# A change to a kernel

A Trainium2 kernel in Tile. Each change is traced through the code before it is run; then its result is given, and at the end why.

## The inputs

From the reference program:

~~~python
D_MODEL = 1024
BATCH = 1
SEQ = 512
DEPTH = 2
CHUNK = 64
N_MIXERS = 2
MLSTM_HEADS = 4
MLSTM_DK = 128
MLSTM_DV = 256
CONV_W = 4
POOL_WINDOWS = (2, 4, 8, 16)
POOL_GROUPS = 4
POOL_GW = D_MODEL // POOL_GROUPS
MEM_LEN = 256
XATTN_HEADS = 4
XATTN_HD = D_MODEL // XATTN_HEADS
D_FF = 4 * D_MODEL
N_A = (DEPTH + 1) // 2
N_B = DEPTH // 2
ALPHA = (2 * DEPTH) ** 0.25
BETA = (8 * DEPTH) ** -0.25
LN_EPS = 1e-5
kernel_name = "hybrid_mlstm_pool_memxattn_trunk"
_drawn_inputs = setup_inputs
def setup_inputs(seed: int = 0) -> dict:
    key = jax.random.key(seed)
    ks = jax.random.split(key, 20)
    H = MLSTM_HEADS
    nqk, nv = 2 * H * MLSTM_DK, H * MLSTM_DV
    p_in = nqk + nv + D_MODEL + 2 * H
    nrm = jax.random.normal
    f_bias = jnp.linspace(3.0, 6.0, H, dtype=jnp.float32)
    gate_b = jnp.concatenate([0.1 * nrm(ks[3], (N_A, H)),
                              f_bias[None, :] + 0.1 * nrm(ks[4], (N_A, H))], axis=-1)
    return {
        "x": nrm(ks[0], (BATCH, SEQ, D_MODEL), jnp.float32),
        "mem": nrm(ks[1], (BATCH, MEM_LEN, D_MODEL), jnp.float32),
        "mlstm_w_in": nrm(ks[2], (N_A, D_MODEL, p_in), jnp.float32) * D_MODEL ** -0.5,
        "mlstm_gate_b": gate_b,
        "mlstm_conv_w": nrm(ks[5], (N_A, CONV_W, nqk), jnp.float32) * CONV_W ** -0.5,
        "mlstm_norm_g": 1.0 + 0.02 * nrm(ks[6], (N_A, nv), jnp.float32),
        "mlstm_w_out": nrm(ks[7], (N_A, nv, D_MODEL), jnp.float32) * (nv ** -0.5) * BETA,
        "pool_w": nrm(ks[8], (N_B, POOL_GROUPS, POOL_GW, POOL_GW), jnp.float32) * (POOL_GW ** -0.5) * BETA,
        "pool_scale": 1.0 + 0.02 * nrm(ks[9], (N_B, D_MODEL), jnp.float32),
        "mem_w_kv": nrm(ks[10], (D_MODEL, 2 * D_MODEL), jnp.float32) * D_MODEL ** -0.5,
        "xattn_wq": nrm(ks[11], (DEPTH, D_MODEL, D_MODEL), jnp.float32) * D_MODEL ** -0.5,
        "xattn_wo": nrm(ks[12], (DEPTH, D_MODEL, D_MODEL), jnp.float32) * (D_MODEL ** -0.5) * BETA,
        "mlp_w1": nrm(ks[13], (DEPTH, D_MODEL, D_FF), jnp.float32) * D_MODEL ** -0.5,
        "mlp_b1": 0.01 * nrm(ks[14], (DEPTH, D_FF), jnp.float32),
        "mlp_w2": nrm(ks[15], (DEPTH, D_FF, D_MODEL), jnp.float32) * (D_FF ** -0.5) * BETA,
        "mlp_b2": 0.01 * nrm(ks[16], (DEPTH, D_MODEL), jnp.float32),
        "ln_g": 1.0 + 0.02 * nrm(ks[17], (DEPTH, 3, D_MODEL), jnp.float32),
        "ln_b": 0.02 * nrm(ks[18], (DEPTH, 3, D_MODEL), jnp.float32),
    }
def setup_inputs(seed=0):
    import zlib
    import numpy as np
    out = dict(_drawn_inputs(seed))
    spreads = {}
    factors = {'mlstm_norm_g': 26.603, 'pool_scale': 25.277, 'mlp_b1': 8.0, 'mlp_b2': 6.289}
    for name, (base, spread) in spreads.items():
        noise = np.random.default_rng([zlib.crc32(name.encode()), seed]).standard_normal(out[name].shape)
        drawn = base * np.exp(spread * noise) if base else spread * noise
        out[name] = __import__('jax').numpy.asarray(drawn.astype(out[name].dtype))
    for name, factor in factors.items():
        out[name] = (out[name] * factor).astype(out[name].dtype)
    return out
~~~

## The kernel

This version passes the check below. Lines that stand in the diff are not repeated here, as marked.

~~~python
import math
from contextlib import ExitStack
import numpy as np
import concourse.bass as bass
import concourse.tile as tile
from concourse import mybir
from concourse._compat import with_exitstack
F32 = mybir.dt.float32
F32R = mybir.dt.float32r
AF = mybir.ActivationFunctionType
ALU = mybir.AluOpType
AX = mybir.AxisListType
P = 128
D = 1024
S = 512
NT = S // P
KC = D // P
M = 256
H = 4
DK = 128
DV = 256
DEPTH = 2
DFF = 4096
ALPHA = (2 * DEPTH) ** 0.25
EPS = 1e-5
WINDOWS = (2, 4, 8, 16)
BAND = P + 16
SEG = [S - P * s for s in range(NT)]
OFF = [sum(SEG[:s]) for s in range(NT)]
WU = 1024
def f32(ap):
    return ap.bitcast(F32)
@with_exitstack
def trunk(ctx: ExitStack, tc: tile.TileContext, a: dict, out: bass.AP):
    nc = tc.nc
    V, A, G, T = nc.vector, nc.scalar, nc.gpsimd, nc.tensor
# ... lines 37 to 48 stand in the diff
    st_p = pool("st", 3)
    acc_p = pool("acc", 4, space=bass.MemoryType.PSUM)
    tmp_p = pool("tmp", 2, space=bass.MemoryType.PSUM)
    aux_p = pool("aux", 2, space=bass.MemoryType.PSUM)
    def ld(dst, src):
        nc.sync.dma_start(dst, src)
    def const_tile(name, shape, key=None, dt=F32):
# ... lines 56 to 75 stand in the diff
    def m_unit(src):
        h, l = unit(src)
        return h.rearrange("p (k m) -> p k m", m=P), l.rearrange("p (k m) -> p k m", m=P)
    def h_units(src):
        us = [unit(src[q]) for q in range(4)]
# ... lines 81 to 187 stand in the diff
    wgh = wgt[:, 0 : KC * 36].rearrange("p (k m) -> p k m", m=36)
# ... lines 189 to 219 stand in the diff
    fa, fe = ga[fs, 0:512], ga[fs, 512:1024]
    m_r, gs_r = gb[0:4, 0:512], gb[0:4, 512:1024]
    V.tensor_scalar(i_r, pg[0:4], gateb[0:4], None, op0=ALU.add)
    A.activation(fa, pg[fs], AF.Abs, bias=gateb[fs], scale=1.0)
    A.activation(fe, fa, AF.Exp, scale=-1.0)
    A.activation(fe, fe, AF.Ln, bias=one_t[fs], scale=1.0)
    V.tensor_scalar(fa, pg[fs], gateb[fs], 0.0, op0=ALU.add, op1=ALU.min)
# ... lines 227 to 308 stand in the diff
            T.matmul(pb[:, :n], sel[:, h], rseg[s], start=True, stop=True)
            gc = gcol[:, s, h : h + 1]
            V.tensor_scalar(w[:, o : o + P], pb[:, :P], gc, None, op0=ALU.add)
            G.affine_select(w[:, o : o + P], w[:, o : o + P], pattern=[[1, P]], compare_op=ALU.is_ge, fill=-1e30, base=0, channel_multiplier=-1)
            A.activation(w[:, o : o + P], w[:, o : o + P], AF.Exp)
# ... lines 314 to 324 stand in the diff
        pn = []
        for t in range(NT):
            pa = acc_p.tile([P, 512], F32, tag="acc", name=f"pa{h}{t}")
# ... lines 328 to 334 stand in the diff
        V.scalar_tensor_tensor(rd, den, -1.0, den, ALU.mult, ALU.max)
        V.tensor_tensor(rd, rd, emcol[:, :, h], ALU.max)
        V.reciprocal(rd, rd)
        c1 = st_p.tile([P, NT], F32, tag="c1", name=f"c1{h}")
        V.tensor_tensor(c1, ssq, rd, ALU.mult)
        V.tensor_tensor(c1, c1, rd, ALU.mult)
        A.activation(c1, c1, AF.Sqrt, bias=eps_t, scale=1.0 / DV)
        V.reciprocal(c1, c1)
        V.tensor_tensor(c1, c1, rd, ALU.mult)
# ... lines 344 to 500 stand in the diff
        k, n = w.shape
        return c(w.reshape(k // P, P, n // P, P).transpose(2, 1, 0, 3)).reshape(n // P, P, -1)
    def half(w):
        k, n = w.shape
        return c(w.reshape(4, 2, P, n // 512, 512).transpose(3, 0, 2, 1, 4)).reshape(n // 512, 4, P, 1024)
    x, mem = inp["x"][0], inp["mem"][0]
    w_in = inp["mlstm_w_in"][0]
    wg = np.zeros((D, 36), w_in.dtype)
    wg[:, 0:4] = w_in[:, 3072:3076]
    wg[:, 32:36] = w_in[:, 3076:3080]
    gb = np.zeros((36, 1), w_in.dtype)
    gb[0:4, 0] = inp["mlstm_gate_b"][0, 0:4]
    gb[32:36, 0] = inp["mlstm_gate_b"][0, 4:8]
    sel = np.zeros((36, H, P), np.float32)
    for h in range(H):
        sel[h, h] = 1.0
        sel[32 + h, h] = 1.0
    band = np.zeros((P, 2, 4, BAND), np.float32)
    for w, win in enumerate(WINDOWS):
        for s in range(P):
            for t in range(s, min(s + win, BAND)):
                band[s, 0, w, t] = np.float32(1.0) / np.float32(min(t + 1, win))
                band[s, 1, w, t] = np.float32(1.0 / win)
            band[s, :, w, s] -= np.float32(1.0)
    w1, w2 = inp["mlp_w1"], inp["mlp_w2"]
    return {
        "ident": np.eye(P, dtype=np.float32),
        "sel": sel,
        "band": band,
        "xT": c(x.T.reshape(KC, P, S).transpose(1, 0, 2)),
        "x": c(x.reshape(NT, P, D).transpose(1, 0, 2)),
        "memT": c(mem.T.reshape(KC, P, M).transpose(1, 0, 2)),
        "w_qk": feat(w_in[:, :1024]),
        "w_v": half(w_in[:, 1024:2048]),
        "w_o": half(w_in[:, 2048:3072]),
        "wg": c(wg.reshape(KC, P, 36).transpose(1, 0, 2)),
        "gateb": gb,
        "convw": c(inp["mlstm_conv_w"][0].reshape(4, KC, P).transpose(2, 1, 0)),
        "normg": c(inp["mlstm_norm_g"][0].reshape(KC, P).T),
        "w_out": half(inp["mlstm_w_out"][0]),
        "w_pool": c(inp["pool_w"][0].reshape(2, 2, 2, P, 256).transpose(0, 3, 1, 2, 4)).reshape(2, P, 1024),
        "pool_scale": c(inp["pool_scale"]),
        "w_k": feat(inp["mem_w_kv"][:, :D]),
        "w_kvv": half(inp["mem_w_kv"][:, D:]),
        "w_q": np.stack([feat(w) for w in inp["xattn_wq"]]),
        "w_ao": np.stack([half(w) for w in inp["xattn_wo"]]),
        "w1": np.stack([feat(w) for w in w1]),
        "b1": c(inp["mlp_b1"].reshape(DEPTH, DFF // P, P).transpose(2, 0, 1)),
        "w2": np.stack([np.stack([half(w[q * D : (q + 1) * D]) for q in range(4)]) for w in w2]),
        "b2": c(inp["mlp_b2"]),
        "ln_g": c(inp["ln_g"]),
        "ln_b": c(inp["ln_b"]),
    }
def kernel(**inputs):
    import concourse.bacc as _bacc
    from concourse.bass_utils import run_bass_kernel_spmd as _run
    nc = _bacc.Bacc("TRN2", target_bir_lowering=False, num_devices=1, dynamic_dma_scratch_size=1024)
    data = _layout({k: np.asarray(v) for k, v in inputs.items()})
    arrays, aps = {}, {}
    for name, v in data.items():
        v = np.ascontiguousarray(v)
        arrays[f"in_{name}"] = v
        aps[name] = nc.dram_tensor(f"in_{name}", v.shape, mybir.dt.from_np(v.dtype), kind="ExternalInput").ap()
    out = nc.dram_tensor("out_0", (S, D), F32, kind="ExternalOutput").ap()
    with tile.TileContext(nc) as tc:
        trunk(tc, aps, out)
    r = _run(nc, [arrays], core_ids=[0])
    return r.results[0]["out_0"].reshape(1, S, D)
~~~

## The check

Each version is built for the chip and then run in the instruction-level simulator with its race detector on. The run must end, and the outputs must be finite and agree with the reference within bounds. A version can fail by a data race, a semaphore race, a deadlock, NaN or inf, wrong values, a read of memory that it has not written, or a refusal by the build. The simulator fills memory that was never written with NaN and refuses most reads of bytes that still belong to an earlier tile. Tile gives a tile its slot at its first write; tiles of one tag take their slots in the order in which the code first writes them, while other ready work may be reordered; a deadlock over slots is found when the kernel is built.

## Change 1, to the kernel above

~~~diff
--- before.py
+++ after.py
@@ -37,12 +37,12 @@
     def pool(name, bufs, **kw):
         return ctx.enter_context(tc.tile_pool(name=name, bufs=bufs, **kw))
     const = pool("const", 1)
-    act_p = pool("act", 4)
-    wh_p = pool("wh", 6)
-    wl_p = pool("wl", 6)
+    act_p = pool("act", 8)
+    wh_p = pool("wh", 5)
+    wl_p = pool("wl", 5)
     raw_p = pool("raw", 3)
     vkv_p = pool("vkv", 8)
-    t5_p = pool("t5", 4)
+    t5_p = pool("t5", 6)
     t2_p = pool("t2", 5)
     xs_p = pool("xs", 5)
     lnp_p = pool("lnp", 1)
@@ -56,20 +56,30 @@
         t = const.tile(shape, dt, name=name)
         ld(t, a[key or name])
         return t
-    def act(name):
-        return act_p.tile([P, KC, S], F32R, tag="act", name=name)
+    class Act:
+        def __init__(self, name):
+            self.t = []
+            for q in range(2):
+                self.t.append([act_p.tile([P, 4, S], F32R, tag="act", name=f"{name}{q}{p}") for p in "hl"])
+        def half(self, q, cols=slice(None)):
+            return self.t[q][0][:, :, cols], self.t[q][1][:, :, cols]
+        def k(self, k, cols=slice(None)):
+            return self.t[k // 4][0][:, k % 4, cols], self.t[k // 4][1][:, k % 4, cols]
     def t5(name, dt=F32):
         return t5_p.tile([P, 1280], dt, tag="t5", name=name)
     def t2(name, n=512, dt=F32):
         return t2_p.tile([P, 516], dt, tag="t2", name=name)[:, :n]
     n_units = [0]
-    def unit(src):
+    def unit(src, tags=None):
         n = n_units[0]
         n_units[0] += 1
         r = raw_p.tile([P, WU], F32, tag="raw", name=f"raw{n}")
         ld(r, src)
-        h = wh_p.tile([P, WU], F32R, tag="wh", name=f"wh{n}")
-        l = wl_p.tile([P, WU], F32R, tag="wl", name=f"wl{n}")
+        if tags is None:
+            h = wh_p.tile([P, WU], F32R, tag="wh", name=f"wh{n}")
+            l = wl_p.tile([P, WU], F32R, tag="wl", name=f"wl{n}")
+        else:
+            h, l = t5(f"wh{n}", F32R)[:, :WU], t5(f"wl{n}", F32R)[:, :WU]
         A.copy(h, r)
         V.tensor_tensor(l, r, f32(h), ALU.subtract)
         return h, l
@@ -81,107 +91,102 @@
         hs = [u[0].rearrange("p (k m) -> p k m", m=512) for u in us]
         ls = [u[1].rearrange("p (k m) -> p k m", m=512) for u in us]
         return [(hs[k // 2][:, k % 2], ls[k // 2][:, k % 2]) for k in range(KC)]
-    def mm3(out_, lh, ll, rh, rl, start, stop):
-        T.matmul(out_, lh, rh, start=start, stop=False)
-        T.matmul(out_, lh, rl, start=False, stop=False)
-        T.matmul(out_, ll, rh, start=False, stop=stop)
-    def split_psum(dh, dl, ps, scale=None):
+    def mm3(out_, l, r, start, stop):
+        T.matmul(out_, l[0], r[0], start=start, stop=False)
+        T.matmul(out_, l[0], r[1], start=False, stop=False)
+        T.matmul(out_, l[1], r[0], start=False, stop=stop)
+    def split_psum(d, ps, scale=None):
+        dh, dl = d
         if scale is None:
             A.copy(dh, ps)
             V.tensor_tensor(dl, ps, f32(dh), ALU.subtract)
         else:
             A.activation(dh, ps, AF.Copy, scale=scale)
             V.scalar_tensor_tensor(dl, ps, scale, f32(dh), ALU.mult, ALU.subtract)
-    ident = const_tile("ident", [P, P])
+    def tok(t):
+        return slice(t * P, (t + 1) * P)
+    def hf_cols(hf):
+        return slice(hf * 512, (hf + 1) * 512)
+    ln_tiles = {}
+    def ln_load(i, j, alloc=None):
+        gb = []
+        for z in "gb":
+            row = []
+            for hf in range(2):
+                if alloc is None:
+                    w = lnp_p.tile([P, 512], F32, tag=f"{z}{hf}", name=f"{z}{i}{j}{hf}")
+                else:
+                    w = alloc(f"{z}{i}{j}{hf}")
+                ld(w, a[f"ln_{z}"][i, j : j + 1, hf_cols(hf)].broadcast_to([P, 512]))
+                row.append(w)
+            gb.append(row)
+        ln_tiles[(i, j)] = gb
+    class LN:
+        def __init__(self, i, j):
+            self.id = f"{i}{j}"
+            self.g, self.b = ln_tiles[(i, j)]
+            self.st = [st_p.tile([P, 2, 6], F32, tag="st", name=f"st{i}{j}{t}", bufs=8) for t in range(NT)]
+        def stat(self, t, hf, x):
+            V.bn_stats(self.st[t][:, hf], x[:, hf_cols(hf)])
+        def finish(self, t, x):
+            n = f"{self.id}{t}"
+            mv = st_p.tile([P, 2], F32, tag="mv", name=f"mv{n}")
+            V.bn_aggr(mv, self.st[t].rearrange("p a b -> p (a b)"))
+            rs = st_p.tile([P, 1], F32, tag="rs", name=f"rs{n}")
+            A.activation(rs, mv[:, 1:2], AF.Sqrt, bias=eps_t, scale=1.0)
+            rr = st_p.tile([P, 1], F32, tag="rr", name=f"rr{n}")
+            V.reciprocal(rr, rs)
+            for hf in range(2):
+                y = x[:, hf_cols(hf)]
+                V.scalar_tensor_tensor(y, y, mv[:, 0:1], self.g[hf], ALU.subtract, ALU.mult)
+                V.scalar_tensor_tensor(y, y, rr, self.b[hf], ALU.mult, ALU.add)
+    def transpose_split(x, t, dst):
+        for q in range(2):
+            ps = tmp_p.tile([P, 512], F32, tag="tmp", name=f"tr{t}{q}")
+            for c in range(4):
+                T.transpose(ps[:, c * P : (c + 1) * P], x[:, (4 * q + c) * P : (4 * q + c + 1) * P], ident)
+            split_psum(dst.half(q, tok(t)), ps.rearrange("p (c t) -> p c t", t=P))
+    def token_proj(name, y, w, t, space=None):
+        ps = acc_p.tile([P, 512], F32, tag="acc", name=name)
+        for k in range(KC):
+            mm3(ps, y.k(k, tok(t)), w[k], start=k == 0, stop=k == KC - 1)
+        return ps
+    def out_proj(name, y, src, x, ln, dst):
+        for hf in range(2):
+            w = h_units(src[hf])
+            for t in range(NT):
+                ps = token_proj(f"{name}{hf}{t}", y, w, t)
+                xs = x[t][:, hf_cols(hf)]
+                V.scalar_tensor_tensor(xs, xs, ALPHA, ps, ALU.mult, ALU.add)
+                ln.stat(t, hf, x[t])
+                if hf == 1:
+                    ln.finish(t, x[t])
+                    transpose_split(x[t], t, dst)
+    def feat_first(name, n, srcs, x, evac):
+        us = [m_unit(srcs(i)) for i in range(n)]
+        ps = [acc_p.tile([P, 512], F32, tag="acc", name=f"{name}{i}") for i in range(n)]
+        for hf in range(2):
+            cs = slice(hf * 256, hf * 256 + 256)
+            for i in range(n):
+                for k in range(KC):
+                    mm3(ps[i][:, cs], (us[i][0][:, k], us[i][1][:, k]), x.k(k, cs), start=k == 0, stop=k == KC - 1)
+        for i in range(n):
+            evac(i, ps[i])
+    def feat_tile(name, src, x, pool_, tag):
+        u = m_unit(src)
+        ps = pool_.tile([P, 512], F32, tag=tag, name=name)
+        for k in range(KC):
+            mm3(ps, (u[0][:, k], u[1][:, k]), x.k(k), start=k == 0, stop=k == KC - 1)
+        return ps
+    zero = t2("zero", 512, F32R)
+    G.memset(f32(zero), 0.0)
+    warm = tmp_p.tile([P, 512], F32, tag="tmp", name="warm")
+    for n in range(9):
+        T.matmul(warm, zero[:, :P], zero, start=True, stop=True)
     eps_t = const.tile([P, 1], F32, name="eps_t")
     V.memset(eps_t, EPS)
     one_t = const.tile([P, 1], F32, name="one_t")
     V.memset(one_t, 1.0)
-    ln_tiles = {}
-    def ln_load(i, j):
-        g = lnp_p.tile([P, D], F32, tag="g", name=f"g{i}{j}")
-        b = lnp_p.tile([P, D], F32, tag="b", name=f"b{i}{j}")
-        ld(g, a["ln_g"][i, j : j + 1, :].broadcast_to([P, D]))
-        ld(b, a["ln_b"][i, j : j + 1, :].broadcast_to([P, D]))
-        ln_tiles[(i, j)] = (g, b)
-    class LN:
-        def __init__(self, i, j, x):
-            self.i, self.j, self.x = i, j, x
-            self.g, self.b = ln_tiles[(i, j)]
-            self.st = [st_p.tile([P, 2, 6], F32, tag="st", name=f"st{i}{j}{t}", bufs=5) for t in range(NT)]
-        def stat(self, t, hf):
-            V.bn_stats(self.st[t][:, hf], self.x[t][:, hf * 512 : (hf + 1) * 512])
-        def finish(self, t):
-            i, j = self.i, self.j
-            mv = st_p.tile([P, 2], F32, tag="mv", name=f"mv{i}{j}{t}")
-            V.bn_aggr(mv, self.st[t].rearrange("p a b -> p (a b)"))
-            rs = st_p.tile([P, 1], F32, tag="rs", name=f"rs{i}{j}{t}")
-            A.activation(rs, mv[:, 1:2], AF.Sqrt, bias=eps_t, scale=1.0)
-            rr = st_p.tile([P, 1], F32, tag="rr", name=f"rr{i}{j}{t}")
-            V.reciprocal(rr, rs)
-            y = self.x[t]
-            V.scalar_tensor_tensor(y, y, mv[:, 0:1], self.g, ALU.subtract, ALU.mult)
-            xn = xs_p.tile([P, D], F32, tag="xs", name=f"x{i}{j}{t}")
-            V.scalar_tensor_tensor(xn, y, rr, self.b, ALU.mult, ALU.add)
-            return xn
-    def transpose_split(xn, t, xh, xl):
-        for q in range(2):
-            ps = tmp_p.tile([P, 512], F32, tag="tmp", name=f"tr{t}{q}")
-            for c in range(4):
-                T.transpose(ps[:, c * P : (c + 1) * P], xn[:, (4 * q + c) * P : (4 * q + c + 1) * P], ident)
-            pv = ps.rearrange("p (c t) -> p c t", t=P)
-            split_psum(xh[:, 4 * q : 4 * q + 4, t * P : (t + 1) * P], xl[:, 4 * q : 4 * q + 4, t * P : (t + 1) * P], pv)
-    def out_proj(name, yh, yl, src, x, ln):
-        new = []
-        w = h_units(src[0])
-        ps = [acc_p.tile([P, 512], F32, tag="acc", name=f"{name}a{t}") for t in range(NT)]
-        for ks in (range(0, 6), range(6, 8)):
-            for t in range(NT):
-                for k in ks:
-                    tt = slice(t * P, (t + 1) * P)
-                    mm3(ps[t], yh[:, k, tt], yl[:, k, tt], *w[k], start=k == 0, stop=k == KC - 1)
-        for t in range(NT):
-            V.scalar_tensor_tensor(x[t][:, :512], x[t][:, :512], ALPHA, ps[t], ALU.mult, ALU.add)
-            ln.stat(t, 0)
-        w = h_units(src[1])
-        for t in range(NT):
-            tt = slice(t * P, (t + 1) * P)
-            p2 = acc_p.tile([P, 512], F32, tag="acc", name=f"{name}b{t}")
-            for k in range(KC):
-                mm3(p2, yh[:, k, tt], yl[:, k, tt], *w[k], start=k == 0, stop=k == KC - 1)
-            V.scalar_tensor_tensor(x[t][:, 512:], x[t][:, 512:], ALPHA, p2, ALU.mult, ALU.add)
-            ln.stat(t, 1)
-            new.append(ln.finish(t))
-        return new
-    def feat_proj(name, n_m, srcs, xh, xl, evac, split_first):
-        m = 0
-        if split_first:
-            us = [m_unit(srcs(i)) for i in range(4)]
-            ps = [acc_p.tile([P, 512], F32, tag="acc", name=f"{name}s{i}") for i in range(4)]
-            for hf in range(2):
-                cs = slice(hf * 256, hf * 256 + 256)
-                for i in range(4):
-                    for k in range(KC):
-                        mm3(ps[i][:, cs], us[i][0][:, k], us[i][1][:, k], xh[:, k, cs], xl[:, k, cs], start=k == 0, stop=k == KC - 1)
-            for i in range(4):
-                evac(i, ps[i])
-            m = 4
-        for i in range(m, n_m):
-            u = m_unit(srcs(i))
-            ps = aux_p.tile([P, 512], F32, tag="aux", name=f"{name}{i}")
-            for k in range(KC):
-                mm3(ps, u[0][:, k], u[1][:, k], xh[:, k], xl[:, k], start=k == 0, stop=k == KC - 1)
-            evac(i, ps)
-    xh, xl = act("x0h"), act("x0l")
-    for q in range(4):
-        r = raw_p.tile([P, 2, S], F32, tag="raw", name=f"xr{q}")
-        ld(r, a["xT"][:, 2 * q : 2 * q + 2])
-        A.copy(xh[:, 2 * q : 2 * q + 2], r)
-        V.tensor_tensor(xl[:, 2 * q : 2 * q + 2], r, f32(xh[:, 2 * q : 2 * q + 2]), ALU.subtract)
-    convw = const_tile("convw", [P, KC, 4])
-    normg = const_tile("normg", [P, KC])
-    gateb = const_tile("gateb", [36, 1])
-    b1 = const_tile("b1", [P, DEPTH, DFF // P])
     wg = raw_p.tile([P, KC, 36], F32, tag="raw", name="wg")
     ld(wg, a["wg"])
     wgt = t5("wgt", F32R)
@@ -189,31 +194,50 @@
     wgl = wgt[:, KC * 36 : 2 * KC * 36].rearrange("p (k m) -> p k m", m=36)
     A.copy(wgh, wg)
     V.tensor_tensor(wgl, wg, f32(wgh), ALU.subtract)
+    x0 = Act("x0")
+    for q in range(4):
+        r = vkv_p.tile([P, 2, 516], F32, tag="vkv", name=f"xr{q}")[:, :, :S]
+        for z in range(2):
+            k = 2 * q + z
+            ld(r[:, z], a["xT"][:, k])
+            h, l = x0.k(k)
+            A.copy(h, r[:, z])
+            V.tensor_tensor(l, r[:, z], f32(h), ALU.subtract)
+    pg = tmp_p.tile([P, 512], F32, tag="tmp", name="pg")
+    for k in range(KC):
+        mm3(pg[:36], (wgh[:, k], wgl[:, k]), x0.k(k), start=k == 0, stop=k == KC - 1)
+    convw = const.tile([P, KC, 4], F32, name="convw")
+    gateb = const.tile([36, 1], F32, name="gateb")
+    qk = Act("qk")
+    def qk_k(h):
+        return qk.k(4 * (h // 2) + h % 2), qk.k(4 * (h // 2) + 2 + h % 2)
+    def conv(c):
+        if c == 0:
+            ps = feat_tile(f"qk{c}", a["w_qk"][c], x0, aux_p, "aux")
+            ld(convw, a["convw"])
+            ld(gateb, a["gateb"])
+        else:
+            ps = feat_tile(f"qk{c}", a["w_qk"][c], x0, aux_p, "aux")
+        ac = t2(f"ac{c}")
+        V.tensor_scalar(ac, ps, convw[:, c, 3:4], None, op0=ALU.mult)
+        for j in range(1, 4):
+            V.scalar_tensor_tensor(ac[:, j:], ps[:, : S - j], convw[:, c, 3 - j : 4 - j], ac[:, j:], ALU.mult, ALU.add)
+        f = t2(f"f{c}")
+        A.activation(f, ac, AF.Silu)
+        h, l = qk_k(c % H)[c // H]
+        if c < H:
+            A.activation(h, f, AF.Copy, scale=DK ** -0.5)
+            V.scalar_tensor_tensor(l, f, DK ** -0.5, f32(h), ALU.mult, ALU.subtract)
+        else:
+            A.copy(h, f)
+            V.tensor_tensor(l, f, f32(h), ALU.subtract)
+    for c in (0, 4):
+        conv(c)
+    ident = const_tile("ident", [P, P])
     sel_f = t2_p.tile([36, H, P], F32, tag="t2", name="sel_f")
     ld(sel_f, a["sel"])
     sel = const.tile([36, H, P], F32R, name="sel")
     A.copy(sel, sel_f)
-    qkh, qkl = act("qkh"), act("qkl")
-    def conv(c, ps):
-        u = t2(f"u{c}", 515)
-        G.memset(u[:, 0:3], 0.0)
-        A.copy(u[:, 3:515], ps)
-        ac = t2(f"ac{c}")
-        V.tensor_scalar(ac, u[:, 0:512], convw[:, c, 0:1], None, op0=ALU.mult)
-        for j in range(1, 4):
-            V.scalar_tensor_tensor(ac, u[:, j : j + 512], convw[:, c, j : j + 1], ac, ALU.mult, ALU.add)
-        f = t2(f"f{c}")
-        A.activation(f, ac, AF.Silu)
-        if c < H:
-            A.activation(qkh[:, c], f, AF.Copy, scale=DK ** -0.5)
-            V.scalar_tensor_tensor(qkl[:, c], f, DK ** -0.5, f32(qkh[:, c]), ALU.mult, ALU.subtract)
-        else:
-            A.copy(qkh[:, c], f)
-            V.tensor_tensor(qkl[:, c], f, f32(qkh[:, c]), ALU.subtract)
-    pg = aux_p.tile([P, 512], F32, tag="aux", name="pg")
-    for k in range(KC):
-        mm3(pg[:36], wgh[:, k], wgl[:, k], xh[:, k], xl[:, k], start=k == 0, stop=k == KC - 1)
-    feat_proj("qk", KC, lambda i: a["w_qk"][i], xh, xl, conv, False)
     ga, gb, bc = t5("ga"), t5("gb"), t5("bc")
     i_r, lf = ga[0:4, 0:512], ga[0:4, 512:1024]
     fs = slice(32, 36)
@@ -227,82 +251,29 @@
     V.tensor_tensor(lf, fa, fe, ALU.subtract)
     V.tensor_tensor_scan(m_r, lf, i_r, 0.0, ALU.add, ALU.max)
     seg = [bc[0:4, OFF[s] : OFF[s] + SEG[s]] for s in range(NT)]
-    rhl = [
-        lnp_p.tile([36, D], F32R, tag="g", name="rhl0"),
-        lnp_p.tile([36, D], F32R, tag="b", name="rhl1"),
-    ]
-    rseg = [rhl[s // 2][:, (s % 2) * SEG[2 * (s // 2)] :][:, : SEG[s]] for s in range(NT)]
-    for r in rhl:
+    rseg = [lnp_p.tile([36, 512], F32R, tag=z, name=f"r{z}")[:, : SEG[s]] for s, z in enumerate(("g0", "g1", "b0", "b1"))]
+    for r in rseg:
         G.memset(f32(r), 0.0)
     for s in range(NT):
         V.tensor_tensor_scan(seg[s], lf[:, s * P :], lf[:, s * P :], 0.0, ALU.add, ALU.bypass)
-        V.tensor_tensor(gs_r[:, s * P : (s + 1) * P], i_r[:, s * P : (s + 1) * P], seg[s][:, :P], ALU.subtract)
+        V.tensor_tensor(gs_r[:, tok(s)], i_r[:, tok(s)], seg[s][:, :P], ALU.subtract)
         V.tensor_tensor(seg[s], seg[s], m_r[:, s * P :], ALU.subtract)
         A.copy(rseg[s][0:4], seg[s])
         V.tensor_tensor(rseg[s][32:36], seg[s], f32(rseg[s][0:4]), ALU.subtract)
     pc = tmp_p.tile([P, 512], F32, tag="tmp", name="pc")
     for s in range(NT):
-        T.transpose(pc[:, s * H : (s + 1) * H], gs_r[:, s * P : (s + 1) * P], ident[:H, :H])
-        T.transpose(pc[:, 16 + s * H : 16 + (s + 1) * H], m_r[:, s * P : (s + 1) * P], ident[:H, :H])
+        T.transpose(pc[:, s * H : (s + 1) * H], gs_r[:, tok(s)], ident[:H, :H])
+        T.transpose(pc[:, 16 + s * H : 16 + (s + 1) * H], m_r[:, tok(s)], ident[:H, :H])
     gcol = const.tile([P, NT, H], F32, name="gcol")
     emcol = const.tile([P, NT, H], F32, name="emcol")
     V.tensor_copy(gcol.rearrange("p a b -> p (a b)"), pc[:, 0:16])
     A.activation(emcol.rearrange("p a b -> p (a b)"), pc[:, 16:32], AF.Exp, scale=-1.0)
-    vh = [vkv_p.tile([P, NT, 258], F32R, tag="vkv", name=f"vh{h}") for h in range(H)]
-    vl = [vkv_p.tile([P, NT, 258], F32R, tag="vkv", name=f"vl{h}") for h in range(H)]
-    for h in range(H):
-        V.memset(f32(vh[h][:, :, 256:258]), 1.0)
-        V.memset(f32(vl[h][:, :, 256:258]), 0.0)
-    for hf in range(2):
-        w = h_units(a["w_v"][hf])
-        for t in range(NT):
-            tt = slice(t * P, (t + 1) * P)
-            ps = acc_p.tile([P, 512], F32, tag="acc", name=f"v{hf}{t}")
-            for k in range(KC):
-                mm3(ps, xh[:, k, tt], xl[:, k, tt], *w[k], start=k == 0, stop=k == KC - 1)
-            for q in range(2):
-                h = 2 * hf + q
-                split_psum(vh[h][:, t, :256], vl[h][:, t, :256], ps[:, q * 256 : (q + 1) * 256])
-    og = [xs_p.tile([P, D], F32, tag="xs", name=f"og{t}") for t in range(NT)]
-    for hf in range(2):
-        w = h_units(a["w_o"][hf])
-        for t in range(NT):
-            tt = slice(t * P, (t + 1) * P)
-            ps = acc_p.tile([P, 512], F32, tag="acc", name=f"o{hf}{t}")
-            for k in range(KC):
-                mm3(ps, xh[:, k, tt], xl[:, k, tt], *w[k], start=k == 0, stop=k == KC - 1)
-            A.activation(og[t][:, hf * 512 : (hf + 1) * 512], ps, AF.Sigmoid)
-    yh, yl = act("yh"), act("yl")
-    kth, ktl, vvh, vvl = [], [], [], []
-    mh = ml = None
-    def kv_part(n):
-        th = vkv_p.tile([P, 1032], F32R, tag="vkv", name=f"kvh{n}")
-        tl = vkv_p.tile([P, 1032], F32R, tag="vkv", name=f"kvl{n}")
-        th, tl = th[:, :1024], tl[:, :1024]
-        if n < 2:
-            for c in range(4):
-                u = m_unit(a["w_k"][4 * n + c])
-                ps = aux_p.tile([P, 512], F32, tag="aux", name=f"k{n}{c}")[:, :M]
-                for k in range(KC):
-                    mm3(ps, u[0][:, k], u[1][:, k], mh[:, k], ml[:, k], start=k == 0, stop=k == KC - 1)
-                split_psum(th[:, c * M : (c + 1) * M], tl[:, c * M : (c + 1) * M], ps)
-            kth.append(th)
-            ktl.append(tl)
-        else:
-            vvh.append(th)
-            vvl.append(tl)
-    def kv_v():
-        for hf in range(2):
-            w = h_units(a["w_kvv"][hf])
-            for mt in range(2):
-                ms = slice(mt * P, (mt + 1) * P)
-                ps = aux_p.tile([P, 512], F32, tag="aux", name=f"vv{hf}{mt}")
-                for k in range(KC):
-                    mm3(ps, mh[:, k, ms], ml[:, k, ms], *w[k], start=k == 0, stop=k == KC - 1)
-                split_psum(vvh[mt][:, hf * 512 : (hf + 1) * 512], vvl[mt][:, hf * 512 : (hf + 1) * 512], ps)
-    for h in range(H):
+    sc = []
+    def scores(h):
         w = t5(f"w{h}")
         sh, sl = t5(f"sh{h}", F32R), t5(f"sl{h}", F32R)
+        sc.append((sh, sl))
+        q, k = qk_k(h)
         for s in range(NT):
             o, n = OFF[s], SEG[s]
             pb = tmp_p.tile([P, 512], F32, tag="tmp", name=f"pb{h}{s}")
@@ -314,11 +285,46 @@
             if n > P:
                 A.activation(w[:, o + P : o + n], pb[:, P:n], AF.Exp, bias=gc, scale=1.0)
             pS = aux_p.tile([P, 512], F32, tag="aux", name=f"pS{h}{s}")
-            ss = slice(s * P, (s + 1) * P)
-            mm3(pS[:, :n], qkh[:, H + h, ss], qkl[:, H + h, ss], qkh[:, h, s * P :], qkl[:, h, s * P :], start=True, stop=True)
+            mm3(pS[:, :n], (k[0][:, tok(s)], k[1][:, tok(s)]), (q[0][:, s * P :], q[1][:, s * P :]), start=True, stop=True)
             V.tensor_tensor(w[:, o : o + n], pS[:, :n], w[:, o : o + n], ALU.mult)
             A.copy(sh[:, o : o + n], w[:, o : o + n])
             V.tensor_tensor(sl[:, o : o + n], w[:, o : o + n], f32(sh[:, o : o + n]), ALU.subtract)
+    for c in (1, 5):
+        conv(c)
+    scores(0)
+    for c in (2, 6, 3, 7):
+        conv(c)
+    scores(1)
+    normg = const_tile("normg", [P, KC])
+    b1 = const_tile("b1", [P, DEPTH, DFF // P])
+    og = [xs_p.tile([P, D], F32, tag="xs", name=f"og{t}") for t in range(NT)]
+    for hf in range(2):
+        w = h_units(a["w_o"][hf])
+        for t in range(NT):
+            ps = token_proj(f"o{hf}{t}", x0, w, t)
+            A.activation(og[t][:, hf_cols(hf)], ps, AF.Sigmoid)
+    vh = [vkv_p.tile([P, NT, 258], F32R, tag="vkv", name=f"vh{h}") for h in range(H)]
+    vl = [vkv_p.tile([P, NT, 258], F32R, tag="vkv", name=f"vl{h}") for h in range(H)]
+    for h in range(H):
+        G.memset(f32(vh[h][:, :, 256:258]), 1.0)
+        G.memset(f32(vl[h][:, :, 256:258]), 0.0)
+    for hf in range(2):
+        w = h_units(a["w_v"][hf])
+        for t in range(NT):
+            ps = token_proj(f"v{hf}{t}", x0, w, t)
+            for q in range(2):
+                h = 2 * hf + q
+                split_psum((vh[h][:, t, :256], vl[h][:, t, :256]), ps[:, q * 256 : (q + 1) * 256])
+    mem = [act_p.tile([P, KC, M], F32R, tag="act", name=f"mem{p}") for p in "hl"]
+    for q in range(2):
+        r = raw_p.tile([P, 4, M], F32, tag="raw", name=f"mr{q}")
+        ld(r, a["memT"][:, 4 * q : 4 * q + 4])
+        qs = slice(4 * q, 4 * q + 4)
+        A.copy(mem[0][:, qs], r)
+        V.tensor_tensor(mem[1][:, qs], r, f32(mem[0][:, qs]), ALU.subtract)
+    y = Act("y")
+    def head(h):
+        sh, sl = sc[h]
         den = st_p.tile([P, NT], F32, tag="den", name=f"den{h}")
         ssq = st_p.tile([P, NT], F32, tag="ssq", name=f"ssq{h}")
         sq = t2(f"sq{h}", 256)
@@ -328,7 +334,7 @@
             pn.append(pa)
             for s in range(t + 1):
                 o = OFF[s] + (t - s) * P
-                mm3(pa[:, :258], sh[:, o : o + P], sl[:, o : o + P], vh[h][:, s], vl[h][:, s], start=s == 0, stop=s == t)
+                mm3(pa[:, :258], (sh[:, o : o + P], sl[:, o : o + P]), (vh[h][:, s], vl[h][:, s]), start=s == 0, stop=s == t)
             V.tensor_copy(den[:, t : t + 1], pa[:, 256:257])
             A.activation(sq, pa[:, :256], AF.Square, accum_out=ssq[:, t : t + 1])
         rd = st_p.tile([P, NT], F32, tag="rd", name=f"rd{h}")
@@ -344,157 +350,197 @@
         for t in range(NT):
             hs = slice(h * DV, (h + 1) * DV)
             V.scalar_tensor_tensor(og[t][:, hs], pn[t][:, :256], c1[:, t : t + 1], og[t][:, hs], ALU.mult, ALU.mult)
-        for cc in range(2):
-            c = 2 * h + cc
+    def head_T(h):
+        for c in (2 * h, 2 * h + 1):
             pt = tmp_p.tile([P, 512], F32, tag="tmp", name=f"yt{c}")
             for t in range(NT):
-                T.transpose(pt[:, t * P : (t + 1) * P], og[t][:, c * P : (c + 1) * P], ident)
-            split_psum(yh[:, c], yl[:, c], pt, scale=normg[:, c : c + 1])
-    mact = act("memT")
-    mflat = mact.rearrange("p a b -> p (a b)")
-    mh = mflat[:, :2048].rearrange("p (k m) -> p k m", m=M)
-    ml = mflat[:, 2048:].rearrange("p (k m) -> p k m", m=M)
-    for q in range(2):
-        r = raw_p.tile([P, 4, M], F32, tag="raw", name=f"mr{q}")
-        ld(r, a["memT"][:, 4 * q : 4 * q + 4])
-        A.copy(mh[:, 4 * q : 4 * q + 4], r)
-        V.tensor_tensor(ml[:, 4 * q : 4 * q + 4], r, f32(mh[:, 4 * q : 4 * q + 4]), ALU.subtract)
-    for n in range(4):
-        kv_part(n)
-    kv_v()
+                T.transpose(pt[:, tok(t)], og[t][:, c * P : (c + 1) * P], ident)
+            split_psum(y.k(c), pt, scale=normg[:, c : c + 1])
+    mk, mv = [], []
+    def mem_k(n):
+        t = [vkv_p.tile([P, 1032], F32R, tag="vkv", name=f"k{n}{p}")[:, :1024] for p in "hl"]
+        for c in range(4):
+            u = m_unit(a["w_k"][4 * n + c])
+            ps = aux_p.tile([P, 512], F32, tag="aux", name=f"k{n}{c}")[:, :M]
+            for k in range(KC):
+                mm3(ps, (u[0][:, k], u[1][:, k]), (mem[0][:, k], mem[1][:, k]), start=k == 0, stop=k == KC - 1)
+            split_psum((t[0][:, c * M : (c + 1) * M], t[1][:, c * M : (c + 1) * M]), ps)
+        mk.append(t)
+    def mem_v():
+        for mt in range(2):
+            mv.append([vkv_p.tile([P, 1032], F32R, tag="vkv", name=f"v{mt}{p}")[:, :1024] for p in "hl"])
+        for hf in range(2):
+            w = h_units(a["w_kvv"][hf])
+            for mt in range(2):
+                ms = tok(mt)
+                ps = aux_p.tile([P, 512], F32, tag="aux", name=f"vv{hf}{mt}")
+                for k in range(KC):
+                    mm3(ps, (mem[0][:, k, ms], mem[1][:, k, ms]), w[k], start=k == 0, stop=k == KC - 1)
+                split_psum((mv[mt][0][:, hf_cols(hf)], mv[mt][1][:, hf_cols(hf)]), ps)
+    head(0)
+    scores(2)
+    head(1)
+    head_T(0)
+    scores(3)
+    head_T(1)
+    head(2)
+    head_T(2)
+    head(3)
+    head_T(3)
+    mem_k(0)
+    mem_k(1)
+    mem_v()
     x = []
     for t in range(NT):
         xt = xs_p.tile([P, D], F32, tag="xs", name=f"xin{t}")
         ld(xt, a["x"][:, t])
         x.append(xt)
+    ln_load(0, 0)
+    xa = Act("xa0")
+    out_proj("mo", y, a["w_out"], x, LN(0, 0), xa)
+    def pool_setup():
+        band = t5("band")[:, : 8 * BAND].rearrange("p (f w t) -> p f w t", f=2, w=4)
+        ld(band, a["band"])
+        psc = t5("psc")[:, :D]
+        ld(psc, a["pool_scale"].broadcast_to([P, D]))
+        wp = [[z.rearrange("p (g k m) -> p g k m", g=2, k=2) for z in unit(a["w_pool"][q], "t5")] for q in range(2)]
+        ln_load(1, 0, t2)
+        d, dst, ln, new = Act("d"), Act("xa1"), LN(1, 0), []
+        def mixer(t, x):
+            for q in range(2):
+                pd = tmp_p.tile([P, 512], F32, tag="tmp", name=f"pd{t}{q}")
+                for c in range(4):
+                    cc = 4 * q + c
+                    cs = slice(cc * P, (cc + 1) * P)
+                    f = 0 if t == 0 else 1
+                    T.matmul(pd[:, tok(c)], x[t][:, cs], band[:, f, cc // 2, :P], start=True, stop=t == 0)
+                    if t > 0:
+                        f = 0 if t == 1 else 1
+                        T.matmul(pd[:, c * P : c * P + 16], x[t - 1][:, cs], band[:, f, cc // 2, P:], start=False, stop=True)
+                split_psum(d.half(q, tok(t)), pd.rearrange("p (c t) -> p c t", t=P))
+            xn = xs_p.tile([P, D], F32, tag="xs", name=f"xp{t}")
+            for hf in range(2):
+                po = acc_p.tile([P, 512], F32, tag="acc", name=f"po{t}{hf}")
+                for g in range(2):
+                    for k in range(2):
+                        w = (wp[hf][0][:, g, k], wp[hf][1][:, g, k])
+                        mm3(po[:, g * 256 : (g + 1) * 256], d.k(4 * hf + 2 * g + k, tok(t)), w, start=k == 0, stop=k == 1)
+                ys = t2(f"ys{t}{hf}")
+                V.tensor_tensor(ys, po, psc[:, hf_cols(hf)], ALU.mult)
+                V.scalar_tensor_tensor(xn[:, hf_cols(hf)], x[t][:, hf_cols(hf)], ALPHA, ys, ALU.mult, ALU.add)
+                ln.stat(t, hf, xn)
+            ln.finish(t, xn)
+            transpose_split(xn, t, dst)
+            new.append(xn)
+        return mixer, new, dst
     for i in range(DEPTH):
-        ln_load(i, 0)
-        ln = LN(i, 0, x)
-        if i == 0:
-            x = out_proj("mo", yh, yl, a["w_out"], x, ln)
-        else:
-            dh, dl = act("dh"), act("dl")
-            band = t5("band")[:, : 8 * BAND].rearrange("p (f w t) -> p f w t", f=2, w=4)
-            ld(band, a["band"])
-            psc = t5("psc")[:, :D]
-            ld(psc, a["pool_scale"].broadcast_to([P, D]))
-            wp = [[z.rearrange("p (g k m) -> p g k m", g=2, k=2) for z in unit(a["w_pool"][q])] for q in range(2)]
-            def window(t):
-                tt = slice(t * P, (t + 1) * P)
-                for q in range(2):
-                    pd = tmp_p.tile([P, 512], F32, tag="tmp", name=f"pd{t}{q}")
-                    for c in range(4):
-                        cc = 4 * q + c
-                        g = cc // 2
-                        cs = slice(cc * P, (cc + 1) * P)
-                        f = 0 if t == 0 else 1
-                        T.matmul(pd[:, c * P : (c + 1) * P], x[t][:, cs], band[:, f, g, :P], start=True, stop=t == 0)
-                        if t > 0:
-                            f = 0 if t == 1 else 1
-                            T.matmul(pd[:, c * P : c * P + 16], x[t - 1][:, cs], band[:, f, g, P:], start=False, stop=True)
-                    split_psum(dh[:, 4 * q : 4 * q + 4, tt], dl[:, 4 * q : 4 * q + 4, tt], pd.rearrange("p (c t) -> p c t", t=P))
-            xnew = []
-            window(0)
-            for t in range(NT):
-                if t + 1 < NT:
-                    window(t + 1)
-                tt = slice(t * P, (t + 1) * P)
-                for hf in range(2):
-                    hs = slice(hf * 512, (hf + 1) * 512)
-                    po = acc_p.tile([P, 512], F32, tag="acc", name=f"po{t}{hf}")
-                    for g in range(2):
-                        for k in range(2):
-                            c = 2 * (2 * hf + g) + k
-                            mm3(po[:, g * 256 : (g + 1) * 256], dh[:, c, tt], dl[:, c, tt], wp[hf][0][:, g, k], wp[hf][1][:, g, k], start=k == 0, stop=k == 1)
-                    ys = t2(f"ys{t}{hf}")
-                    V.tensor_tensor(ys, po, psc[:, hs], ALU.mult)
-                    V.scalar_tensor_tensor(x[t][:, hs], x[t][:, hs], ALPHA, ys, ALU.mult, ALU.add)
-                    ln.stat(t, hf)
-                xnew.append(ln.finish(t))
-            x = xnew
-        xh, xl = act(f"xa{i}h"), act(f"xa{i}l")
-        for t in range(NT):
-            transpose_split(x[t], t, xh, xl)
-        qh, ql = act(f"q{i}h"), act(f"q{i}l")
+        q_ = Act(f"q{i}")
         def evq(c, ps):
-            split_psum(qh[:, c], ql[:, c], ps, scale=1.0 / 16.0)
-        feat_proj(f"q{i}", KC, lambda m: a["w_q"][i, m], xh, xl, evq, True)
-        oh, ol = act(f"o{i}h"), act(f"o{i}l")
-        for h in range(H):
+            split_psum(q_.k(c), ps, scale=1.0 / 16.0)
+        o_ = Act(f"o{i}")
+        probs, pts = {}, {}
+        def attn_scores(h):
             hk = slice((h % 2) * 512, (h % 2) * 512 + 512)
-            kh = kth[h // 2][:, hk].rearrange("p (c m) -> p c m", c=2)
-            kl = ktl[h // 2][:, hk].rearrange("p (c m) -> p c m", c=2)
+            kh, kl = [z[:, hk].rearrange("p (c m) -> p c m", c=2) for z in mk[h // 2]]
             prob = []
             for tp in range(2):
                 ps = aux_p.tile([P, 512], F32, tag="aux", name=f"s{i}{h}{tp}")
-                for t2_ in range(2):
-                    t = 2 * tp + t2_
-                    tt = slice(t * P, (t + 1) * P)
+                for t_ in range(2):
                     for c in range(2):
-                        mm3(ps[:, t2_ * M : (t2_ + 1) * M], qh[:, 2 * h + c, tt], ql[:, 2 * h + c, tt], kh[:, c], kl[:, c], start=c == 0, stop=c == 1)
+                        mm3(ps[:, t_ * M : (t_ + 1) * M], q_.k(2 * h + c, tok(2 * tp + t_)), (kh[:, c], kl[:, c]), start=c == 0, stop=c == 1)
                 nm = st_p.tile([P, 2], F32, tag="nm", name=f"nm{i}{h}{tp}")
                 V.tensor_reduce(nm, ps.rearrange("p (a b) -> p a b", a=2), AX.X, ALU.max, negate=True)
                 pr = t2(f"pr{i}{h}{tp}")
                 sm = st_p.tile([P, 2], F32, tag="sm", name=f"sm{i}{h}{tp}")
-                for t2_ in range(2):
-                    A.activation(pr[:, t2_ * M : (t2_ + 1) * M], ps[:, t2_ * M : (t2_ + 1) * M], AF.Exp, bias=nm[:, t2_ : t2_ + 1], scale=1.0, accum_out=sm[:, t2_ : t2_ + 1])
+                for t_ in range(2):
+                    ms = slice(t_ * M, (t_ + 1) * M)
+                    A.activation(pr[:, ms], ps[:, ms], AF.Exp, bias=nm[:, t_ : t_ + 1], scale=1.0, accum_out=sm[:, t_ : t_ + 1])
                 V.reciprocal(sm, sm)
-                for t2_ in range(2):
-                    V.tensor_scalar(pr[:, t2_ * M : (t2_ + 1) * M], pr[:, t2_ * M : (t2_ + 1) * M], sm[:, t2_ : t2_ + 1], None, op0=ALU.mult)
+                for t_ in range(2):
+                    ms = slice(t_ * M, (t_ + 1) * M)
+                    V.tensor_scalar(pr[:, ms], pr[:, ms], sm[:, t_ : t_ + 1], None, op0=ALU.mult)
                 prob.append(pr)
-            pth = t5(f"pth{i}{h}", F32R)[:, :1024].rearrange("p (a b) -> p a b", a=2)
-            ptl = t5(f"ptl{i}{h}", F32R)[:, :1024].rearrange("p (a b) -> p a b", a=2)
+            probs[h] = prob
+        def attn_T(h):
+            z = [t5(f"pt{i}{h}{p}", F32R)[:, :1024].rearrange("p (a b) -> p a b", a=2) for p in "hl"]
             for mt in range(2):
                 pt = tmp_p.tile([P, 512], F32, tag="tmp", name=f"pt{i}{h}{mt}")
                 for t in range(NT):
-                    T.transpose(pt[:, t * P : (t + 1) * P], prob[t // 2][:, (t % 2) * M + mt * P : (t % 2) * M + (mt + 1) * P], ident)
-                split_psum(pth[:, mt], ptl[:, mt], pt)
+                    o = (t % 2) * M + mt * P
+                    T.transpose(pt[:, tok(t)], probs[h][t // 2][:, o : o + P], ident)
+                split_psum((z[0][:, mt], z[1][:, mt]), pt)
+            pts[h] = z
+        def attn_out(h):
+            z = pts[h]
             for c in range(2):
-                po = acc_p.tile([P, 512], F32, tag="acc", name=f"ov{i}{h}{c}")
+                po = aux_p.tile([P, 512], F32, tag="aux", name=f"ov{i}{h}{c}")
                 ds = slice(h * 256 + c * P, h * 256 + (c + 1) * P)
                 for mt in range(2):
-                    mm3(po, vvh[mt][:, ds], vvl[mt][:, ds], pth[:, mt], ptl[:, mt], start=mt == 0, stop=mt == 1)
-                split_psum(oh[:, 2 * h + c], ol[:, 2 * h + c], po)
+                    mm3(po, (mv[mt][0][:, ds], mv[mt][1][:, ds]), (z[0][:, mt], z[1][:, mt]), start=mt == 0, stop=mt == 1)
+                split_psum(o_.k(2 * h + c), po)
+        def q_tile(m):
+            evq(m, feat_tile(f"q{i}{m}", a["w_q"][i, m], xa, acc_p, "acc"))
+        feat_first(f"q{i}", 4, lambda m: a["w_q"][i, m], xa, evq)
+        attn_scores(0)
+        q_tile(4)
+        attn_scores(1)
+        q_tile(5)
+        attn_T(0)
+        q_tile(6)
+        attn_T(1)
+        q_tile(7)
+        attn_scores(2)
+        attn_scores(3)
+        attn_out(0)
+        attn_out(1)
+        attn_T(2)
+        attn_out(2)
+        attn_T(3)
+        attn_out(3)
         ln_load(i, 1)
-        ln = LN(i, 1, x)
-        x = out_proj(f"ao{i}", oh, ol, a["w_ao"][i], x, ln)
-        xh, xl = act(f"xm{i}h"), act(f"xm{i}l")
-        for t in range(NT):
-            transpose_split(x[t], t, xh, xl)
+        xm = Act(f"xm{i}")
+        out_proj(f"ao{i}", o_, a["w_ao"][i], x, LN(i, 1), xm)
         b2 = t5(f"b2{i}")[:, :D]
         ld(b2, a["b2"][i : i + 1, :].broadcast_to([P, D]))
         for t in range(NT):
             V.scalar_tensor_tensor(x[t], x[t], ALPHA, b2, ALU.mult, ALU.add)
         ln_load(i, 2)
-        ln = LN(i, 2, x)
-        new = []
+        ln = LN(i, 2)
         for q in range(4):
-            hh, hl = act(f"h{i}{q}h"), act(f"h{i}{q}l")
+            hid = Act(f"h{i}{q}")
             def evh(c, ps):
                 r = t2(f"r{i}{q}{c}")
                 A.activation(r, ps, AF.Relu, bias=b1[:, i, 8 * q + c : 8 * q + c + 1], scale=1.0)
                 s = t2(f"s{i}{q}{c}")
                 V.tensor_tensor(s, r, r, ALU.mult)
-                A.activation(hh[:, c], r, AF.Square)
-                V.tensor_tensor(hl[:, c], s, f32(hh[:, c]), ALU.subtract)
-            feat_proj(f"h{i}{q}", 8, lambda m: a["w1"][i, 8 * q + m], xh, xl, evh, q == 0)
+                h, l = hid.k(c)
+                A.activation(h, r, AF.Square)
+                V.tensor_tensor(l, s, f32(h), ALU.subtract)
+            first = 0
+            if q == 0:
+                feat_first(f"h{i}{q}", 4, lambda m: a["w1"][i, m], xm, evh)
+                first = 4
+            for m in range(first, KC):
+                evh(m, feat_tile(f"h{i}{q}{m}", a["w1"][i, 8 * q + m], xm, aux_p, "aux"))
+            if q == 3 and i + 1 < DEPTH:
+                mixer, xnew, xa = pool_setup()
             for hf in range(2):
                 w = h_units(a["w2"][i, q, hf])
-                hs = slice(hf * 512, (hf + 1) * 512)
+                hs = hf_cols(hf)
                 for t in range(NT):
-                    tt = slice(t * P, (t + 1) * P)
-                    ps = acc_p.tile([P, 512], F32, tag="acc", name=f"m{i}{q}{hf}{t}")
-                    for k in range(KC):
-                        mm3(ps, hh[:, k, tt], hl[:, k, tt], *w[k], start=k == 0, stop=k == KC - 1)
+                    ps = token_proj(f"m{i}{q}{hf}{t}", hid, w, t)
                     V.tensor_tensor(x[t][:, hs], x[t][:, hs], ps, ALU.add)
                     if q == 3:
-                        ln.stat(t, hf)
+                        ln.stat(t, hf, x[t])
                         if hf == 1:
-                            xn = ln.finish(t)
-                            new.append(xn)
-                            if i == DEPTH - 1:
-                                ld(out[t * P : (t + 1) * P], xn)
-        x = new
+                            ln.finish(t, x[t])
+                            if i + 1 < DEPTH:
+                                mixer(t, x)
+                            else:
+                                for z in range(2):
+                                    ld(out[tok(t), hf_cols(z)], x[t][:, hf_cols(z)])
+        if i + 1 < DEPTH:
+            x = xnew
 def _layout(inp):
     c = np.ascontiguousarray
     def feat(w):
~~~

### Trace

1. The diff, hunk by hunk.
- Pools: `act` goes from 4 x 16384 B to 8 x 8192 B, `wh`/`wl` 6 to 5, `t5` 4 to 6.
- `Act` is four `act` tiles (two K halves, high and low). `unit` may put its pair in `t5`.
- Helpers: `mm3` and `split_psum` take pairs. `ln_load` makes four 512-wide tiles, optionally in `t2`. LN works in place, with `st` at 8 bufs. `out_proj` transposes inside its token loop.
- Start: warm-up matmuls, xT staged in `vkv`, and `pg` in `tmp`. `conv` reads PSUM directly.
- mLSTM: `rseg` becomes four `lnp` tiles, and `scores`, `head` and `head_T` are interleaved.
- Memory K/V: two `act` tiles, `mem`, and four pairs in `vkv`.
- Layers: `pool_setup`/`mixer` run inside layer 0's last MLP loop, attention is interleaved, and the output is stored in halves.

2. Space, since it is near the limit. `act` 65536, `wh`+`wl` 40960, `raw` 12288, `vkv` 33024, `t5` 30720, `t2` 5 x 2080 = 10400, `xs` 20480, `lnp` 4 x 2048 = 8192. These give 221600. Constants rounded to 32 B: 512+32+32+128+32+32+256+2048+64+64 = 3200. `st`: 8 x 64 plus nine small tags of 3 x 32 = 1376. The total is 226176 B. 224 KiB less the kernel's 1024 B scratch is 228352 B, so it fits by about 2000 B.

3. Is `conv` still the same filter? It forms `ps[t]*convw[3]`, then adds `ps[t-j]*convw[3-j]` into `ac[:, j:]`. For j=3 the width is 509 on both sides. Columns below j receive nothing, which replaces the three zero columns. `convw` is loaded before its first read. Each instruction has one PSUM tensor input. The values hold.

4. Do `qk` indices collide? Head 0 maps to k=0 and 2, head 1 to 1 and 3, head 2 to 4 and 6, head 3 to 5 and 7. `conv(c)` writes `qk_k(c % H)[c // H]`. All eight are distinct, and each is written before its `scores`.

5. `act` slots through the mLSTM. `x0` takes 4 and `qk` 4. After the last `x0` read in the `v` projection its four slots are enough for `mem` and `y` half 0. `y` half 1 is first written in `head_T(2)`, after `scores(3)`, so `qk` is free. `xa0` then takes the two remaining `qk` slots and the two of `mem`, whose reads all precede it. No cycle arises here.

6. `t5` in the same part: `wgt` ends at `pg`. After `scores(0)` and `scores(1)` the live ones are `sh0, sl0, sh1, sl1`. `head(0)` precedes `scores(2)`, which needs three, so at most five are live. `head(1)` precedes `scores(3)`. Six slots suffice.

7. `vkv`: four `xr` tiles end before `vh`/`vl` fill eight slots, and `mk`/`mv` come after `head(3)`. `feat_first` holds four of five `wh` and four `acc` banks. Both fit.

8. Attention in layer 0. `probs` 0 and 1 hold four `t2` slots, and `attn_T(0)`, `attn_T(1)` free them before scores 2 and 3. `q_` takes `y`'s slots, `o_` first writes after `q_tile(7)` and takes `xa`'s, and `xm` takes `q_`'s. The first `hid` takes `o_`'s. At q=3 the tag holds exactly `xm` (4) and `hid` (4).

9. The fused end of layer 0. `pool_setup` makes `d, dst = Act("d"), Act("xa1")`. Its `t5` demand is `band`, `psc` and 4 for `wp`, six of six, with `b2` finished. `ln_load(1, 0, t2)` holds four `t2` slots and `ys` uses the fifth. `st` holds 4+4. `xs` holds four `x` plus `xp0`, and `xp1` needs `x[0]`, last read in `mixer(1)`. These close.

10. Does `act` have room for `d` and `xa1`? At hf=1, t=0, `ps = token_proj(..., hid, w, t)` reads columns `tok(0)` of all four `hid` tiles, then `mixer(0, x)` runs. `split_psum(d.half(q, tok(t)), ...)` for q=0 and 1 first-writes all four `d` tiles, taking `xm`'s four slots. Then `transpose_split(xn, t, dst)` first-writes `xa1`. Live tiles are `hid` 4 + `d` 4, eight of eight. `d` stays live until `mixer(3)`. So the first `xa1` tile needs a `hid` slot, and `hid` is read by the token projections of t=1, 2 and 3.

11. Can those later projections be moved ahead of the blocked write? They do not depend on `xa1` data. The `tmp` tag has two bufs: `tr00` and `tr01` fill both, and each is released only by its `split_psum` into `xa1`. The projection for t=1 uses `acc`, evacuates into `x[1]`, and may go ahead. Next in `acc` order come `po10` and `po11` of `mixer(1)`, and only then the projection for t=2.

12. Can `po10` be written? Its matmul reads `d.k(4 * hf + 2 * g + k, tok(1))`, produced from `pd10` in `tmp`. `pd10` needs the slot of `tr00`. That slot waits on the split into `xa1` half 0, which waits on `hid`. `hid` waits on the t=2 and t=3 projections, whose `acc` tiles come behind `po10`. Four free `acc` banks do not help, because first writes within a tag keep code order.

13. The cycle is therefore `xa1` slot -> `hid` release -> t=2 `acc` tile -> `po10` -> `d` at t=1 -> `pd10` in `tmp` -> `tr00` release -> `xa1` slot. Could a slot come from elsewhere? `xm`'s four went to `d`, `mem`, `y`, `xa0`, `q_` and `o_` were already recycled, and `d` halves 0 and 1 are both written at t=0. None is left. Even in the most favourable order, twelve tiles are wanted from eight slots.

14. Remaining places. `out_proj` with `dst` keeps only source 4 + destination 4 live. In layer 1, `q1` would reuse slots after `mixer(3)`. The final `ld(out[...])` covers both halves of each token tile. `band` matmuls read the old `x[t-1]`, preserved because the mixer writes `xn`, not `x`.

15. Weighing: the arithmetic and space checks close. The slot cycle at the first mixer trip depends on no timing and should be found when Tile schedules the kernel, before any simulated value. The forecast is a deadlock.

Verdict before the run: it deadlocks (chance of passing: 4 in 100).

### Result

The version deadlocked.

~~~text
DeadlockException: Deadlock detected!
Tile g110_6960 (needed by I-6961, InstDMACopy from kernel.py::54) is waiting for a slot of tag 'g0' of pool 'lnp' (bufs=1); all of that tag's slots are held by g020_3548.
Tile g111_6962 (needed by I-6963, InstDMACopy from kernel.py::54) is waiting for a slot of tag 'g1' of pool 'lnp' (bufs=1); all of that tag's slots are held by g021_3550.
Tile b110_6964 (needed by I-6965, InstDMACopy from kernel.py::54) is waiting for a slot of tag 'b0' of pool 'lnp' (bufs=1); all of that tag's slots are held by b020_3552.
Tile b111_6966 (needed by I-6967, InstDMACopy from kernel.py::54) is waiting for a slot of tag 'b1' of pool 'lnp' (bufs=1); all of that tag's slots are held by b021_3554.
Tile wh131_6296 (needed by I-6298, InstTensorCopy from kernel.py::83) is waiting for a slot of tag 'wh' of pool 'wh' (bufs=5); all of that tag's slots are held by wh126_5794, wh127_5800, wh128_5806, wh129_5812, wh130_6290.
Tile raw134_6560 (needed by I-6561, InstDMACopy from kernel.py::54) is waiting for a slot of tag 'raw' of pool 'raw' (bufs=3); all of that tag's slots are held by raw131_6294, raw132_6300, raw133_6306.
Tile xa10h_5652 (needed by I-5917, InstTensorCopy from kernel.py::101) is waiting for a slot of tag 'act' of pool 'act' (bufs=8); all of that tag's slots are held by d0h_5648, d0l_5649, d1h_5650, d1l_5651, h030h_5324, h030l_5325, h031h_5326, h031l_5327.
Tile pd10_5963 (needed by I-5964, InstMatmult from kernel.py::416) is waiting for a slot of tag 'tmp' of pool 'tmp' (bufs=2); all of that tag's slots are held by tr00_5912, tr01_5919.
If the tiles on a line above must be live at the same time, raise bufs= for their tag or give some of them another tag.
  line 611, in kernel: with tile.TileContext(nc) as tc:
~~~

## Trying a fix

Steps 10 to 13 found this fault: `xa10h_5652` waits on tag `act`, whose 8 slots hold four `d` and four `h03` tiles, while `pd10_5963` waits behind `tr00` and `tr01`. The `lnp`, `wh` and `raw` lines follow from it. One repair is to write `xa1` only after the last read of `hid`.

~~~diff
--- before.py
+++ after.py
@@ -431,5 +431,4 @@
                 ln.stat(t, hf, xn)
             ln.finish(t, xn)
-            transpose_split(xn, t, dst)
             new.append(xn)
         return mixer, new, dst
@@ -542,4 +541,6 @@
         if i + 1 < DEPTH:
             x = xnew
+            for t in range(NT):
+                transpose_split(x[t], t, xa)
 def _layout(inp):
     c = np.ascontiguousarray
~~~

The mixers stay in the token loop with only `hid` and `d` live, eight `act` tiles for eight slots. After t=3 `hid` is free, and the moved transposes write `xa1` there; `q1` then takes the slots of `d`. No space is added, and `xs` still needs five slots because layer 1 keeps the four `xp` tiles anyway. The counts of `t2`, `t5`, `st` and `tmp` close. The remaining risk is a value or build fault that the deadlock hid. Chance of passing: 88 in 100.

The patched version passed the check.

The pass confirms that eight `act` slots suffice once the transposes follow the token loop, and that the deadlock hid no second fault that this check finds; it does not show a run on a chip, where the patched version was not run. The patch cures the fault for the check. It gives up issuing the `xa1` transposes between the last projections of layer 0, while `mixer` itself stays in that loop.

## Why change 1 failed

The rule is that tiles of one tag are first written in code order, and a slot is freed only by the last use of its tile. A read that would free a slot therefore cannot sit, through any chain of tags, behind the write that waits for that slot. This is Tile's slot rule, stated with the check.

Before the change the MLP loop of layer 0 ended before `window(0)`, and `transpose_split(x[t], t, xh, xl)` ran in a separate loop after the pool stage. So every read of the hidden activations came in code order before any mixer or destination tile.

On a chip. The build stops while the instructions are being ordered, so no program exists and nothing reaches a chip.

The trace in hindsight. Steps 10 to 13 decided it and hold as to the cycle: `hid` 4 plus `d` 4 fill eight slots, `tr00` and `tr01` hold `tmp`, and `po10` stands before the t=2 projection in `acc`. Step 13's "Even in the most favourable order, twelve tiles are wanted from eight slots" is too strong: `hid`, `d` and `xa1` are wanted together only while `hid` is kept live, and the patched version, with its transposes after the last read of `hid`, needs eight. The byte sum of step 2 recounts to 226176. The `t5`, `t2`, `st` and `xs` counts of step 9 hold too, as the pass of the patched version bears out.

To carry over. When a consumer stage is fused into the token loop of its producer, count the slots of each tag at the first trip with the producer's whole input still live, then follow the first-write order of every shared tag, PSUM tags included, to see whether the reads that would release a slot queue behind the blocked write.
